# MoE block size raised from 64 to 128 tokens, with re-laid expert scratch buffers and a down projection that writes token-major rows straight into PSUM

A Trainium2 kernel in raw Bass, reviewed for correctness before it was run.

## The reference

~~~python
import math
import jax, jax.numpy as jnp
from jax import lax
import numpy as np
D_MODEL = 1024
BATCH = 1
SEQ = 512
DEPTH = 1
PLE_DIM = 256
ATTN_WIDTH = D_MODEL // 2
DIFF_HEADS = 4
DIFF_HEAD_DIM = ATTN_WIDTH // DIFF_HEADS // 2
CONV_WIDTH = D_MODEL // 2
CONV_KERNEL = 31
N_EXPERTS = 32
TOP_K = 4
EXPERT_FF = D_MODEL
SWIGLU_ALPHA = 1.702
SWIGLU_LIMIT = 7.0
Q_BLOCK = 128
MOE_BLOCK = 128
EPS = 1e-5
IN_COLS = 3 * ATTN_WIDTH + 2 * CONV_WIDTH + 2 * D_MODEL
kernel_name = "hybrid_diffattn_conformer_moe_ple"
def rms_norm(x, g):
    x32 = x.astype(jnp.float32)
    y = x32 * lax.rsqrt(jnp.mean(x32 * x32, axis=-1, keepdims=True) + EPS)
    return (y * g.astype(jnp.float32)).astype(x.dtype)
def layer_norm(x, g, b):
    x32 = x.astype(jnp.float32)
    mu = jnp.mean(x32, axis=-1, keepdims=True)
    xc = x32 - mu
    y = xc * lax.rsqrt(jnp.mean(xc * xc, axis=-1, keepdims=True) + EPS)
    return (y * g.astype(jnp.float32) + b.astype(jnp.float32)).astype(x.dtype)
def diff_attention(q, k, v, lam, lam_init, g_subln):
    B, S, _ = q.shape
    H, d = DIFF_HEADS, DIFF_HEAD_DIM
    q32 = q.reshape(B, S, H, 2, d).astype(jnp.float32)
    k32 = k.reshape(B, S, H, 2, d).astype(jnp.float32)
    v = v.reshape(B, S, H, 2 * d)
    scale = d ** -0.5
    kpos = jnp.arange(S)
    def block(i):
        q0 = i * Q_BLOCK
        qb = lax.dynamic_slice_in_dim(q32, q0, Q_BLOCK, axis=1)
        s = jnp.einsum('bqhcd,bkhcd->bhcqk', qb, k32) * scale
        qpos = q0 + jnp.arange(Q_BLOCK)
        s = jnp.where(qpos[:, None] >= kpos[None, :], s, -jnp.inf)
        pr = jax.nn.softmax(s, axis=-1)
        attn = pr[:, :, 0] - lam * pr[:, :, 1]
        return jnp.einsum('bhqk,bkhe->bqhe', attn.astype(v.dtype), v)
    o = lax.map(block, jnp.arange(S // Q_BLOCK))
    o = jnp.transpose(o, (1, 0, 2, 3, 4)).reshape(B, S, H, 2 * d)
    o = rms_norm(o, g_subln) * (1.0 - lam_init)
    return o.reshape(B, S, H * 2 * d)
def conformer_conv(c, w_dw, b_dw, g_ln, b_ln):
    z = c[..., :CONV_WIDTH] * jax.nn.sigmoid(c[..., CONV_WIDTH:])
    z = lax.conv_general_dilated(
        z, w_dw[:, None, :], window_strides=(1,),
        padding=[(CONV_KERNEL - 1, 0)],
        dimension_numbers=('NWC', 'WIO', 'NWC'),
        feature_group_count=CONV_WIDTH) + b_dw
    z = layer_norm(z, g_ln, b_ln)
    return jax.nn.silu(z)
def moe(u, w_router, b_router, w_gu, b_gu, w_down, b_down):
    B, S, D = u.shape
    N = B * S
    A = N * TOP_K
    xt = u.reshape(N, D)
    logits = (xt @ w_router + b_router).astype(jnp.float32)
    top_val, top_idx = lax.top_k(logits, TOP_K)
    gates = jax.nn.softmax(top_val, axis=-1).astype(xt.dtype)
    e_flat = top_idx.reshape(A)
    order = jnp.argsort(e_flat)
    e_sorted = e_flat[order]
    tok_sorted = order // TOP_K
    g_sorted = gates.reshape(A)[order]
    counts = jnp.bincount(e_flat, length=N_EXPERTS)
    start = jnp.cumsum(counts) - counts
    padded = (counts + MOE_BLOCK - 1) // MOE_BLOCK * MOE_BLOCK
    pend = jnp.cumsum(padded)
    pstart = pend - padded
    pos_sorted = pstart[e_sorted] + (jnp.arange(A) - start[e_sorted])
    n_blocks = -(-A // MOE_BLOCK) + N_EXPERTS
    R = n_blocks * MOE_BLOCK
    row_tok = jnp.zeros((R,), jnp.int32).at[pos_sorted].set(tok_sorted.astype(jnp.int32))
    row_gate = jnp.zeros((R,), xt.dtype).at[pos_sorted].set(g_sorted)
    block_expert = jnp.clip(
        jnp.searchsorted(pend, jnp.arange(n_blocks) * MOE_BLOCK, side='right'),
        0, N_EXPERTS - 1)
    def expert_block(args):
        e, rows = args
        xb = xt[rows]
        gu = xb @ w_gu[e] + b_gu[e]
        gate = jnp.minimum(gu[:, ::2], SWIGLU_LIMIT)
        lin = jnp.clip(gu[:, 1::2], -SWIGLU_LIMIT, SWIGLU_LIMIT)
        glu = gate * jax.nn.sigmoid(gate * SWIGLU_ALPHA)
        return ((lin + 1.0) * glu) @ w_down[e] + b_down[e]
    y = lax.map(expert_block, (block_expert, row_tok.reshape(n_blocks, MOE_BLOCK)))
    y = y.reshape(R, D) * row_gate[:, None]
    out = jnp.zeros((N, D), xt.dtype).at[row_tok].add(y)
    return out.reshape(B, S, D)
def setup_inputs(seed: int = 0) -> dict:
    key = jax.random.key(seed)
    ks = iter(jax.random.split(key, 32))
    def nrm(shape, fan_in):
        return jax.random.normal(next(ks), shape, jnp.float32) * (fan_in ** -0.5)
    def gain(shape):
        return 1.0 + 0.02 * jax.random.normal(next(ks), shape, jnp.float32)
    def small(shape, s=0.02):
        return s * jax.random.normal(next(ks), shape, jnp.float32)
    L, D, E, F = DEPTH, D_MODEL, N_EXPERTS, EXPERT_FF
    return {
        "x": jax.random.normal(next(ks), (BATCH, SEQ, D), jnp.float32),
        "p": jax.random.normal(next(ks), (DEPTH, BATCH, SEQ, PLE_DIM), jnp.float32),
        "g_mix": gain((L, D)),
        "w_in": nrm((L, D, IN_COLS), D),
        "lambda_q1": small((L, DIFF_HEAD_DIM), 0.1),
        "lambda_k1": small((L, DIFF_HEAD_DIM), 0.1),
        "lambda_q2": small((L, DIFF_HEAD_DIM), 0.1),
        "lambda_k2": small((L, DIFF_HEAD_DIM), 0.1),
        "g_subln": gain((L, 2 * DIFF_HEAD_DIM)),
        "w_attn_out": nrm((L, ATTN_WIDTH, D), ATTN_WIDTH),
        "w_dw": nrm((L, CONV_KERNEL, CONV_WIDTH), CONV_KERNEL),
        "b_dw": small((L, CONV_WIDTH)),
        "g_conv_ln": gain((L, CONV_WIDTH)),
        "b_conv_ln": small((L, CONV_WIDTH)),
        "w_conv_out": nrm((L, CONV_WIDTH, D), CONV_WIDTH),
        "w_o": nrm((L, D, D), D),
        "g_ffn": gain((L, D)),
        "w_router": nrm((L, D, E), D),
        "b_router": small((L, E), 0.01),
        "w_gate_up": nrm((L, E, D, 2 * F), D),
        "b_gate_up": small((L, E, 2 * F)),
        "w_down": nrm((L, E, F, D), F),
        "b_down": small((L, E, D)),
        "w_ple": nrm((L, PLE_DIM, D), PLE_DIM),
        "g_ple": gain((L, D)),
        "w_ple_gate": nrm((L, D, D), D),
        "g_final": gain((D,)),
    }
def reference(x, p, g_mix, w_in, lambda_q1, lambda_k1, lambda_q2, lambda_k2, g_subln,
              w_attn_out, w_dw, b_dw, g_conv_ln, b_conv_ln, w_conv_out, w_o, g_ffn,
              w_router, b_router, w_gate_up, b_gate_up, w_down, b_down,
              w_ple, g_ple, w_ple_gate, g_final):
    h = x
    splits = np.cumsum([ATTN_WIDTH, ATTN_WIDTH, ATTN_WIDTH, 2 * CONV_WIDTH, D_MODEL]).tolist()
    for i in range(DEPTH):
        u = rms_norm(h, g_mix[i])
        proj = u @ w_in[i]
        q, k, v, c_in, gate_a, gate_b = jnp.split(proj, splits, axis=-1)
        lam_init = 0.8 - 0.6 * math.exp(-0.3 * i)
        lam = (jnp.exp(jnp.sum(lambda_q1[i] * lambda_k1[i]).astype(jnp.float32))
               - jnp.exp(jnp.sum(lambda_q2[i] * lambda_k2[i]).astype(jnp.float32))
               + lam_init)
        a = diff_attention(q, k, v, lam, lam_init, g_subln[i]) @ w_attn_out[i]
        b = conformer_conv(c_in, w_dw[i], b_dw[i], g_conv_ln[i], b_conv_ln[i]) @ w_conv_out[i]
        m = jax.nn.sigmoid(gate_a) * a + jax.nn.sigmoid(gate_b) * b
        h = h + m @ w_o[i]
        h = h + moe(rms_norm(h, g_ffn[i]), w_router[i], b_router[i],
                    w_gate_up[i], b_gate_up[i], w_down[i], b_down[i])
        h = h + (p[i] @ w_ple[i]) * jax.nn.sigmoid(rms_norm(h, g_ple[i]) @ w_ple_gate[i])
    return rms_norm(h, g_final)
_drawn_inputs = setup_inputs
def setup_inputs(seed=0):
    import zlib
    import numpy as np
    out = dict(_drawn_inputs(seed))
    spreads = {}
    factors = {'b_conv_ln': 3.356,
     'b_gate_up': 6.061,
     'b_down': 6.936,
     'g_ple': 131.88,
     'g_final': 22.187,
     'g_conv_ln': 2.7,
     'g_subln': 2.771}
    for name, (base, spread) in spreads.items():
        noise = np.random.default_rng([zlib.crc32(name.encode()), seed]).standard_normal(out[name].shape)
        drawn = base * np.exp(spread * noise) if base else spread * noise
        out[name] = __import__('jax').numpy.asarray(drawn.astype(out[name].dtype))
    for name, factor in factors.items():
        out[name] = (out[name] * factor).astype(out[name].dtype)
    return out
~~~

## The kernel before

This version passed the check below.

Parts that the change does not touch are left out, as marked.

~~~python
from contextlib import ExitStack
import concourse.bass as bass
from concourse import mybir
F32 = mybir.dt.float32
I32 = mybir.dt.int32
U32 = mybir.dt.uint32
ALU = mybir.AluOpType
ACT = mybir.ActivationFunctionType
AX_X = mybir.AxisListType.X
P = 128
BANK = 512
EPS = 1e-5
NEG = -1e30
SLOTS = 6
BT = 64
def trunk_layer(nc, x, p, g_mix, w_in, lambda_q1, lambda_k1, lambda_q2, lambda_k2, g_subln,
                w_attn_out, w_dw, b_dw, g_conv_ln, b_conv_ln, w_conv_out, w_o, g_ffn,
                w_router, b_router, w_gate_up, b_gate_up, w_down, b_down,
                w_ple, g_ple, w_ple_gate, g_final, out):
    S, D = x.shape[1], x.shape[2]
    AW = w_attn_out.shape[1]
    CW = w_conv_out.shape[1]
    PLE = p.shape[3]
    E = w_router.shape[2]
    F = w_down.shape[2]
    TAPS = w_dw.shape[1]
    HD = g_subln.shape[1]
    H = AW // HD
    QD = HD // 2
    TOP = 4
    TB = S // P
    KD = D // P
    FT = F // P
    CT = CW // P
    PAD = TAPS - 1
    ZW = S + PAD + 2
    MAXB = 64
    SCALE = float(QD) ** -0.5
    LAM_INIT = 0.2
    ALPHA, LIMIT = 1.702, 7.0
    assert (S, D, AW, CW, E, F, H) == (512, 1024, 512, 512, 32, 1024, 4) and TB == 4
    x_t = x.rearrange("a (t q) d -> q (a t) d", q=P)
    p_t = p.rearrange("l a (t q) d -> q (l a t) d", q=P)
    out_t = out.rearrange("a (t q) d -> q (a t) d", q=P)
    u_rows = nc.dram_tensor("u_rows", (S, D), F32, kind="Internal").ap()
    sum_rows = nc.dram_tensor("sum_rows", (S + BT, D), F32, kind="Internal").ap()
    w_in_v = w_in.rearrange("l (k q) n -> q (l k) n", q=P)
    w_ao_v = w_attn_out.rearrange("l (k q) n -> q (l k) n", q=P)
    w_co_v = w_conv_out.rearrange("l (k q) n -> q (l k) n", q=P)
# ... lines 50 to 61 left out
    with ExitStack() as ctx:
        def sb(name, shape, dt=F32):
            return ctx.enter_context(nc.sbuf_tensor(name, shape, dt))
        def sem(name):
            return ctx.enter_context(nc.semaphore(name))
        ps = ctx.enter_context(nc.psum_tensor("ps", [P, 8, BANK], F32))
        ring = sb("ring", [P, SLOTS, 4096])
        X = sb("X", [P, TB * D])
        UT = sb("UT", [P, KD * S])
# ... lines 71 to 85 left out
        pple = R1[:, :].rearrange("p (t d) -> p t d", t=TB)
        v_sb = R2[:, 0:2048].rearrange("p (t n) -> p t n", t=TB)
        z = R2[:, 2048:2048 + CT * ZW].rearrange("p (t s) -> p t s", t=CT)
        C0 = 2048 + CT * ZW
        conv = R2[:, C0:C0 + 2048].rearrange("p (t s) -> p t s", t=CT)
        u_tok = R2[:, 0:4096].rearrange("p (t d) -> p t d", t=TB)
        ex = R4[:, 0:2048].rearrange("p (b c k) -> p b c k", b=2, c=2)
        a_T = R4[:, 2048:3072].rearrange("p (b s) -> p b s", b=2)
        sg = R4[:, 3072:5120].rearrange("p (t s) -> p t s", t=4)
        junk = R4[:, 0:D]
        xg = R4[0:BT, 0:1024]
        b_dn = R4[0:E, 0:1024]
        y_sb = R4[0:BT, 1024:2048]
        xT = R4[:, 2048:2560].rearrange("p (k n) -> p k n", k=KD)
        hT = R4[:, 2560:3072].rearrange("p (k n) -> p k n", k=FT)
        yT = R4[:, 3072:3584].rearrange("p (k n) -> p k n", k=KD)
        gl_b = R4[:, 3584:4096].rearrange("p (b t g n) -> p b t g n", b=2, t=2, g=2)
        gate_b = R4[:, 4096:4352].rearrange("p (b t n) -> p b t n", b=2, t=2)
        lin_b = R4[:, 4352:4608].rearrange("p (b t n) -> p b t n", b=2, t=2)
        sig_b = R4[:, 4608:4864].rearrange("p (b t n) -> p b t n", b=2, t=2)
        lg_b = R4[:, 4864:5120].rearrange("p (b t n) -> p b t n", b=2, t=2)
        q0 = C0
        def rt(n):
            nonlocal q0
            q0 += n
            return R2[:, q0 - n:q0]
        lg = rt(TB * E).rearrange("p (t e) -> p t e", t=TB)
        eq = rt(TB * TOP * E).rearrange("p (t k e) -> p t k e", t=TB, k=TOP)
        eqs = rt(TB * TOP * E).rearrange("p (t k e) -> p t k e", t=TB, k=TOP)
        mask = rt(TB * E).rearrange("p (t e) -> p t e", t=TB)
        slot = rt(TB * E).rearrange("p (t e) -> p t e", t=TB)
        big = rt(7 * E).rearrange("p (a e) -> p a e", a=7)
        assert q0 <= C0 + 2048
        oh_j = UT[:, 0:16 * BT].rearrange("p (t k j) -> p t k j", t=TB, k=TOP)
        oh_r = UT[:, 1024:4096].rearrange("p (t k a b) -> p t k a b", t=TB, k=TOP, a=3)
        ident = sb("ident", [P, P])
        ones = sb("ones", [P, P])
        before = sb("before", [P, P])
        cmask = sb("cmask", [P, P])
        iota = sb("iota", [P, BT])
        tokid = sb("tokid", [P, TB])
        spare = sb("spare", [BT, 1])
        gsub = sb("gsub", [P, HD])
        cvec = sb("cvec", [P, CT, TAPS + 3])
        bias = sb("bias", [P, E, FT, 2])
        bias_e = sb("bias_e", [P, FT, 2])
        b_rt = sb("b_rt", [P, E])
        w_rt = sb("w_rt", [P, KD, E])
# ... lines 134 to 149 left out
        topi = sb("topi", [P, TB, 8], U32)
        topf = sb("topf", [P, TB, TOP])
        gd = sb("gd", [P, TB, TOP])
        ge = sb("ge", [P, TB, TOP])
        gs = sb("gs", [P, TB])
        gr = sb("gr", [P, TB])
        gate = sb("gate", [P, TB, TOP])
        gdense = sb("gdense", [P, TB, E])
        gdT = R4[0:E, 2048:2560]
        nblk = sb("nblk", [P, E])
        cum = sb("cum", [P, E])
        startf = sb("startf", [P, E + 1])
        starti = sb("starti", [P, E + 1], I32)
        slk = sb("slk", [P, TB * TOP])
        sli = sb("sli", [P, TB * TOP], I32)
        slj = sb("slj", [P, 2, TB * TOP], I32)
        slf = sb("slf", [P, 2, TB * TOP])
        tabf = R4[0:BT, 2560:2688].rearrange("p (a b) -> p a b", a=2)
        inval = R4[0:BT, 2688:2752]
        gate_tab = sb("gate_tab", [BT, MAXB])
        from_tab = sb("from_tab", [BT, MAXB], I32)
        to_tab = sb("to_tab", [BT, MAXB], I32)
        from_c = sb("from_c", [BT, 1], I32)
        to_c = sb("to_c", [BT, 1], I32)
        gate_c = sb("gate_c", [BT, 1])
        x_in = sem("x_in")
        small_in = sem("small_in")
        gains_in = [sem("gain0_in"), sem("gain1_in")]
        p_in = sem("p_in")
        bdn_in = sem("bdn_in")
        ring_in = [sem(f"ring_in{s}") for s in range(SLOTS)]
        consts = sem("consts")
        zpad0 = sem("zpad0")
        dve_step = sem("dve_step")
# ... lines 184 to 242 left out
        ple_out = sem("ple_out")
        u_stored = sem("u_stored")
        sum_stored = sem("sum_stored")
        gathered = sem("gathered")
        scattered = sem("scattered")
        cols_ready = sem("cols_ready")
        x_turned = sem("x_turned")
        xT_ready = sem("xT_ready")
        gu_done = sem("gu_done")
        gu_read = sem("gu_read")
        gate_ready = sem("gate_ready")
        sig_ready = sem("sig_ready")
        h_ready = sem("h_ready")
        dve_block = sem("dve_block")
        down_done = sem("down_done")
        yT_ready = sem("yT_ready")
        y_turned = sem("y_turned")
        y_ready = sem("y_ready")
        y_free = sem("y_free")
        passed = {"pe": sem("pe_passed"), "pool": sem("pool_passed")}
        h2_in = sem("h2_in")
        pg = sem("pg")
        pg_sig = sem("pg_sig")
        h3_half = sem("h3_half")
        out_ready = sem("out_ready")
        out_stored = sem("out_stored")
        SMALL = 12 * 16
        multiplied = {"conv_a": (proj, 4), "conv_g": (proj, 8), "q": (proj, 12), "k": (proj, 16), "v": (proj, 20),
                      "ga0": (gates, 4), "gb0": (gates, 4), "ga1": (gates, 8), "gb1": (gates, 8),
# ... lines 272 to 282 left out
        GUC, DNC = 4, 2
# ... lines 284 to 293 left out
        def _(sp):
# ... lines 295 to 311 left out
            with sp.Fori(1, E) as e:
                first = sp.value_load(starti[0:1, bass.ds(e, 1)], min_val=1, max_val=MAXB - 1)
                for c in range(SLOTS):
                    if c < GUC:
                        sp.wait_ge(gu_done, first * GUC + (c + 1))
                    else:
                        sp.wait_ge(down_done, first * DNC + (c + 1 - GUC))
                    sp.dma_start(chunk_slot(c), expert_chunk(e, c)).then_inc(ring_in[c], 16)
            total = sp.value_load(starti[0:1, E:E + 1], min_val=1, max_val=MAXB - 1)
# ... lines 321 to 330 left out
        def _(pool):
            n = 0
            def link(ins):
# ... lines 334 to 336 left out
                pool.wait_ge(pool_step, n)
            nc.gpsimd.memset(ones[:, :], 1.0).then_inc(consts, 1)
            link(nc.gpsimd.memset(ident[:, :], 0.0))
            link(nc.gpsimd.memset(before[:, :], 1.0))
            link(nc.gpsimd.memset(cmask[:, :], 0.0))
            nc.gpsimd.affine_select(out=ident[:, :], in_=ident[:, :], compare_op=ALU.not_equal, fill=1.0,
                                    base=0, pattern=[[-1, P]], channel_multiplier=1).then_inc(consts, 1)
            nc.gpsimd.affine_select(out=before[:, :], in_=before[:, :], compare_op=ALU.is_gt, fill=0.0,
                                    base=0, pattern=[[1, P]], channel_multiplier=-1).then_inc(consts, 1)
            nc.gpsimd.affine_select(out=cmask[:, :], in_=cmask[:, :], compare_op=ALU.is_ge, fill=NEG,
                                    base=0, pattern=[[-1, P]], channel_multiplier=1).then_inc(consts, 1)
            nc.gpsimd.iota(iota[:, :], pattern=[[1, BT]], base=0, channel_multiplier=0,
                           allow_small_or_imprecise_dtypes=True).then_inc(consts, 1)
            nc.gpsimd.iota(tokid[:, :], pattern=[[P, TB]], base=0, channel_multiplier=1,
                           allow_small_or_imprecise_dtypes=True).then_inc(consts, 1)
            nc.gpsimd.iota(spare[:, :], pattern=[[0, 1]], base=S, channel_multiplier=1,
                           allow_small_or_imprecise_dtypes=True).then_inc(consts, 1)
            nc.gpsimd.memset(epsc[:, 0:1], EPS).then_inc(consts, 1)
            nc.gpsimd.memset(epsc[:, 1:2], EPS / (1.0 - LAM_INIT) ** 2).then_inc(consts, 1)
            nc.gpsimd.memset(z[:, :, 0:PAD], 0.0).then_inc(zpad0, 1)
            pool.wait_ge(normed, 2 * TB)
            nc.gpsimd.dma_start(u_rows.rearrange("(t q) d -> q t d", q=P), u_tok).then_inc(u_stored, 16)
            link(nc.gpsimd.memset(y_sb, 0.0))
            nc.gpsimd.dma_start(sum_rows[S:S + BT, :], y_sb).then_inc(sum_stored, 16)
            pool.wait_ge(sum_stored, 16)
            pool.wait_ge(base_ready, 2 * TB)
            nc.gpsimd.dma_start(sum_rows[0:S, :].rearrange("(t q) d -> q t d", q=P), x_sb)\
                .then_inc(sum_stored, 16)
            pool.wait_ge(u_stored, 16)
            pool.wait_ge(tables, 1)
            total = pool.value_load(starti[0:1, E:E + 1], min_val=1, max_val=MAXB - 1)
# ... lines 368 to 373 left out
            with pool.Fori(0, total) as b:
# ... lines 375 to 384 left out
                pool.wait_ge(cols_ready, b * 3 + 3)
                pool.wait_ge(y_ready, (b + 1) * 2)
                nc.gpsimd.sem_inc(passed["pool"], 1)
                nc.gpsimd.indirect_dma_start(out=sum_rows[:, :],
# ... lines 389 to 395 left out
        def _(act):
# ... lines 397 to 404 left out
            def load(dst, src):
                act.dma_start(dst, src).then_inc(small_in, 16)
            act.dma_start(gB[0][:, :], g_mix.to_broadcast([P, D])).then_inc(gains_in[0], 16)
            act.dma_start(gB[1][:, :], g_ffn.to_broadcast([P, D])).then_inc(gains_in[1], 16)
            load(R1[0:TAPS, 0:512], w_dw.rearrange("l j c -> (l j) c"))
            load(R1[TAPS:TAPS + 1, 0:512], b_dw)
# ... lines 411 to 417 left out
            load(w_rt[:, :, :], w_router.rearrange("l (k q) e -> q (l k) e", q=P))
            act.wait_ge(consts, 9)
            act.wait_ge(x_in, 16)
            for t in range(TB):
# ... lines 422 to 424 left out
            for t in range(TB):
                for h in range(2):
                    act.wait_ge(turned, 2 * t + h + 1)
                    nc.scalar.activation(uT[:, 4 * h:4 * h + 4, t * P:(t + 1) * P],
                                         ps[:, 4 + (2 * t + h) % 4, :].rearrange("p (k s) -> p k s", k=4),
                                         ACT.Copy).then_inc(turned_out, 1)
            act.wait_ge(zpad0, 1)
            for i in range(20):
# ... lines 433 to 459 left out
            def turned_a(i):
                w = (i % TB + 1) * P
                act.wait_ge(a_turned, i + 1)
                if i >= 2:
                    act.wait_ge(pv, i - 1)
                nc.scalar.activation(a_T[:, i % 2, 0:w], ps[:, i % 2, 0:w], ACT.Copy).then_inc(a_out, 1)
            def results(i):
                h, t = i // TB, i % TB
                act.wait_ge(pv, i + 1)
                nc.scalar.activation(o_tok[:, t, h * HD:(h + 1) * HD], ps[:, 2, (i % 4) * P:(i % 4 + 1) * P],
                                     ACT.Copy).then_inc(o_cp, 1)
                act.wait_ge(o_cp, i + 1)
                nc.scalar.activation(ps[:, 2, (i % 4) * P:(i % 4 + 1) * P],
                                     o_tok[:, t, h * HD:(h + 1) * HD],
                                     ACT.Square, accum_out=oss[:, t, h:h + 1]).then_inc(o_sq, 1)
            NI = H * TB
# ... lines 476 to 496 left out
            for h in range(H):
                act.wait_ge(o_turned, h + 1)
                nc.scalar.activation(o_T[:, h, :], ps[:, h, :], ACT.Copy).then_inc(o_out, 1)
            for k in range(KD):
                b = 4 * ((k + 1) % 2)
# ... lines 502 to 508 left out
            for t in range(TB):
# ... lines 510 to 513 left out
                for h in range(2):
                    act.wait_ge(turned, 8 + 2 * t + h + 1)
                    nc.scalar.activation(uT[:, 4 * h:4 * h + 4, t * P:(t + 1) * P],
                                         ps[:, 4 + (2 * t + h) % 4, :].rearrange("p (k s) -> p k s", k=4),
                                         ACT.Copy).then_inc(turned_out, 1)
            act.dma_start(gB[0][:, :], g_ple.to_broadcast([P, D])).then_inc(gains_in[0], 16)
            act.wait_ge(normed, 2 * TB)
            act.dma_start(gB[1][:, :], row(g_final).to_broadcast([P, D])).then_inc(gains_in[1], 16)
            act.dma_start(b_dn, b_down.rearrange("l e d -> (l e) d")).then_inc(bdn_in, 16)
            act.wait_ge(top_ready, 1)
            nc.scalar.activation(ge[:, :, :], gd[:, :, :], ACT.Exp).then_inc(gexp, 1)
            for k in range(PLE // P):
                act.wait_ge(ptr, k + 1)
                nc.scalar.activation(pT[:, k, :], ps[:, 2 + k, :], ACT.Copy).then_inc(pT_out, 1)
            for i in range(2 * TB):
                act.wait_ge(ple_mm, i + 1)
                nc.scalar.activation(pple[:, i // 2, (i % 2) * 512:(i % 2 + 1) * 512], ps[:, 4 + i % 2, :],
                                     ACT.Copy).then_inc(ple_out, 1)
            act.wait_ge(gd_turned, 1)
            nc.scalar.activation(gdT, ps[0:E, 6, :], ACT.Copy).then_inc(gdT_out, 1)
            act.wait_ge(tables, 1)
            total = act.value_load(starti[0:1, E:E + 1], min_val=1, max_val=MAXB - 1)
            with act.Fori(0, total) as b:
                act.wait_ge(x_turned, b + 1)
                nc.scalar.activation(xT, ps[:, 4, :].rearrange("p (k n) -> p k n", k=KD), ACT.Copy)\
                    .then_inc(xT_ready, 1)
                for c in range(GUC):
                    act.wait_ge(gate_ready, b * GUC + c + 1)
                    nc.scalar.activation(sig_b[:, c % 2], gate_b[:, c % 2], ACT.Sigmoid, scale=ALPHA)\
                        .then_inc(sig_ready, 1)
                act.wait_ge(down_done, b * DNC + 2 * DNC)
                nc.scalar.activation(yT, ps[:, 5, :].rearrange("p (k n) -> p k n", k=KD), ACT.Copy)\
                    .then_inc(yT_ready, 1)
                act.wait_ge(cols_ready, b * 3 + 3)
                act.wait_ge(y_free, b + 1)
                act.wait_ge(y_turned, b + 1)
                for h in range(2):
                    nc.scalar.activation(y_sb[:, h * 512:(h + 1) * 512], ps[0:BT, 6 + h, :], ACT.Copy,
                                         scale=gate_c[:, 0:1]).then_inc(y_ready, 1)
            act.wait_ge(h2_in, 16)
            for t in range(TB):
                link(nc.scalar.activation(junk, x_sb[:, t, :], ACT.Square, accum_out=ss[:, t:t + 1]))
            nc.scalar.activation(rs[:, :], ss[:, :], ACT.Sqrt, bias=epsc[:, 0:1], scale=1.0 / D)\
                .then_inc(roots, 1)
            for t in range(TB):
                for h in range(2):
                    act.wait_ge(turned, 16 + 2 * t + h + 1)
                    nc.scalar.activation(uT[:, 4 * h:4 * h + 4, t * P:(t + 1) * P],
                                         ps[:, 4 + (2 * t + h) % 4, :].rearrange("p (k s) -> p k s", k=4),
                                         ACT.Copy).then_inc(turned_out, 1)
            for i in range(2 * TB):
                act.wait_ge(pg, i + 1)
# ... lines 566 to 574 left out
        def _(dve):
# ... lines 576 to 581 left out
            def norm(src, dst, g):
                for t in range(TB):
                    nc.vector.scalar_tensor_tensor(dst[:, t, :], src[:, t, :], rr[:, t:t + 1], g[:, :],
                                                   ALU.mult, ALU.mult).then_inc(normed, 1)
            dve.wait_ge(roots, 1)
            dve.wait_ge(gains_in[0], 16)
# ... lines 588 to 602 left out
            for t in range(CT):
                dve.wait_ge(z_ready, t + 1)
                nc.vector.tensor_scalar(conv[:, t, :], z[:, t, 0:S], cvec[:, t, 0:1],
                                        cvec[:, t, TAPS:TAPS + 1], ALU.mult, ALU.add).then_inc(conv_tap, 1)
            with dve.Fori(1, TAPS) as j:
                for t in range(CT):
                    dve.wait_ge(conv_tap, j * CT + (t + 1 - CT))
                    nc.vector.scalar_tensor_tensor(conv[:, t, :], z[:, t, bass.ds(j, S)],
                                                   cvec[:, t, bass.ds(j, 1)], conv[:, t, :],
                                                   ALU.mult, ALU.add).then_inc(conv_tap, 1)
            dve.wait_ge(conv_tap, TAPS * CT)
            dve.wait_ge(lam_exp, 1)
# ... lines 615 to 627 left out
            def mix(i):
# ... lines 629 to 634 left out
                nc.vector.scalar_tensor_tensor(ex[:, b, 0, 0:w], ex[:, b, 1, 0:w], nrl[:, b:b + 1],
                                               ex[:, b, 0, 0:w], ALU.mult, ALU.add).then_inc(mixed, 1)
            NI = H * TB
            for i in range(NI + 1):
# ... lines 639 to 650 left out
            for t in range(CT):
                nc.vector.tensor_tensor(conv[:, t, :], conv[:, t, :], ex[:, 0, 1, :], ALU.mult).then_inc(conv_n, 1)
            dve.wait_ge(o_root, 1)
            link(nc.vector.reciprocal(orr[:, :, :], ors[:, :, :]))
# ... lines 655 to 659 left out
            for t in range(CT):
                dve.wait_ge(conv_ready, t + 1)
                link(nc.vector.tensor_scalar(conv[:, t, :], conv[:, t, :], cvec[:, t, TAPS + 1:TAPS + 2],
                                             cvec[:, t, TAPS + 2:TAPS + 3], ALU.mult, ALU.add))
                nc.vector.tensor_tensor(conv[:, t, :], conv[:, t, :], sg[:, t, :], ALU.mult).then_inc(conv_out, 1)
            for k in range(KD):
                b = 4 * ((k + 1) % 2)
# ... lines 667 to 673 left out
            for t in range(TB):
# ... lines 675 to 681 left out
                nc.vector.scalar_tensor_tensor(u_tok[:, t, :], x_sb[:, t, :], rr[:, t:t + 1], gB[1][:, :],
                                               ALU.mult, ALU.mult).then_inc(normed, 1)
            dve.wait_ge(logits, 1)
            link(nc.vector.tensor_tensor(lg, ps[:, 0, 0:TB * E].rearrange("p (t e) -> p t e", t=TB),
# ... lines 686 to 691 left out
            for t in range(TB):
                link(nc.vector.max_index(topi[:, t, :], top[:, t, :], lg[:, t, :]))
            link(nc.vector.tensor_copy(topf[:, :, :], topi[:, :, 0:TOP]))
            for t in range(TB):
                link(nc.vector.tensor_tensor(eq[:, t], iota[:, 0:E].unsqueeze(1).to_broadcast([P, TOP, E]),
                                             topf[:, t, :].unsqueeze(2).to_broadcast([P, TOP, E]),
                                             ALU.is_equal))
            nc.vector.tensor_reduce(mask, eq.rearrange("p t k e -> p t e k"), AX_X, ALU.add)\
                .then_inc(mask_ready, 1)
            dve.wait_ge(gexp, 1)
            link(nc.vector.tensor_reduce(gs[:, :], ge[:, :, :], AX_X, ALU.add))
            link(nc.vector.reciprocal(gr[:, :], gs[:, :]))
            link(nc.vector.tensor_tensor(gate[:, :, :], ge[:, :, :],
                                         gr[:, :].unsqueeze(2).to_broadcast([P, TB, TOP]), ALU.mult))
            for t in range(TB):
                link(nc.vector.tensor_tensor(eqs[:, t], eq[:, t],
                                             gate[:, t, :].unsqueeze(2).to_broadcast([P, TOP, E]), ALU.mult))
            nc.vector.tensor_reduce(gdense[:, :, :], eqs.rearrange("p t k e -> p t e k"), AX_X, ALU.add)\
                .then_inc(gd_ready, 1)
            dve.wait_ge(gd_ready, 1)
            dve.wait_ge(counts, 1)
            cnt = ps[:, 1, TB * E:(TB + 1) * E]
            for a in range(7):
                nc.vector.tensor_scalar(big[:, a, :], cnt, float(BT * (a + 1)), None, ALU.is_gt)\
                    .then_inc(dve_step, 1)
            n += 7
            dve.wait_ge(dve_step, n)
            link(nc.vector.tensor_reduce(nblk[:, :], big.rearrange("p a e -> p e a"), AX_X, ALU.add))
            link(nc.vector.tensor_scalar(nblk[:, :], nblk[:, :], 1.0, None, ALU.add))
            link(nc.vector.memset(startf[:, 0:1], 0.0))
            link(nc.vector.tensor_tensor_scan(startf[:, 1:E + 1], ones[:, 0:E], nblk[:, :], 0.0, ALU.mult, ALU.add))
            link(nc.vector.tensor_copy(starti[:, :], startf[:, :]))
            for t in range(TB):
                link(nc.vector.scalar_tensor_tensor(slot[:, t, :], startf[:, 0:E], float(BT),
                                                    ps[:, 1, t * E:(t + 1) * E], ALU.mult, ALU.add))
            for t in range(TB):
                link(nc.vector.tensor_tensor(eqs[:, t], eq[:, t],
                                             slot[:, t, :].unsqueeze(1).to_broadcast([P, TOP, E]), ALU.mult))
            link(nc.vector.tensor_reduce(slk[:, :].rearrange("p (t k) -> p t k", t=TB), eqs, AX_X, ALU.add))
            link(nc.vector.tensor_copy(sli[:, :], slk[:, :]))
            link(nc.vector.tensor_scalar(slj[:, 0, :], sli[:, :], BT - 1, None, ALU.bitwise_and))
            link(nc.vector.tensor_scalar(slj[:, 1, :], sli[:, :], 6, None, ALU.logical_shift_right))
            link(nc.vector.tensor_copy(slf[:, :, :], slj[:, :, :]))
            dve.wait_ge(turned_out, 16)
            nj = TB * TOP
            link(nc.vector.tensor_tensor(oh_j.rearrange("p t k j -> p (t k) j"),
                                         iota[:, :].unsqueeze(1).to_broadcast([P, nj, BT]),
                                         slf[:, 0, :].unsqueeze(2).to_broadcast([P, nj, BT]), ALU.is_equal))
            link(nc.vector.tensor_tensor(oh_r[:, :, :, 2, :].rearrange("p t k b -> p (t k) b"),
                                         iota[:, :].unsqueeze(1).to_broadcast([P, nj, BT]),
                                         slf[:, 1, :].unsqueeze(2).to_broadcast([P, nj, BT]), ALU.is_equal))
            link(nc.vector.tensor_tensor(oh_r[:, :, :, 1, :].rearrange("p t k b -> p (t k) b"),
                                         oh_r[:, :, :, 2, :].rearrange("p t k b -> p (t k) b"),
                                         gate[:, :, :].rearrange("p t k -> p (t k)").unsqueeze(2)
                                         .to_broadcast([P, nj, BT]), ALU.mult))
            for t in range(TB):
                nc.vector.tensor_scalar(oh_r[:, t, :, 0, :], oh_r[:, t, :, 2, :], tokid[:, t:t + 1], None, ALU.mult)\
                    .then_inc(onehots, 1)
            dve.wait_ge(table, 1)
            tab = ps[0:BT, 7, 0:3 * MAXB].rearrange("p (a b) -> p a b", a=3)
            link(nc.vector.tensor_copy(tabf[:, 0, :], tab[:, 0, :]))
            link(nc.vector.tensor_copy(gate_tab[:, :], tab[:, 1, :]))
            link(nc.vector.tensor_scalar(inval, tab[:, 2, :], -1.0, 1.0, ALU.mult, ALU.add))
            link(nc.vector.scalar_tensor_tensor(tabf[:, 1, :], inval, spare[:, 0:1], tabf[:, 0, :],
                                                ALU.mult, ALU.add))
            link(nc.vector.tensor_copy(from_tab[:, :], tabf[:, 0, :]))
            nc.vector.tensor_copy(to_tab[:, :], tabf[:, 1, :]).then_inc(tables, 1)
            for i in range(2 * TB):
                dve.wait_ge(bdn, i + 1)
                xs = x_sb[:, i // 2, (i % 2) * 512:(i % 2 + 1) * 512]
                nc.vector.tensor_tensor(xs, xs, ps[:, 2 + i % 2, :], ALU.add).then_inc(base_ready, 1)
            dve.wait_ge(tables, 1)
            nc.vector.sem_inc(gu_read, GUC)
            with dve.Fori(0, E) as e:
                first = dve.value_load(starti[0:1, bass.ds(e, 1)], min_val=0, max_val=MAXB - 1)
                last = dve.value_load(starti[0:1, bass.ds(e + 1, 1)], min_val=1, max_val=MAXB - 1)
                nc.vector.tensor_copy(bias_e[:, :, :], bias[:, bass.ds(e, 1), :, :]
                                      .rearrange("p a i g -> p (a i) g")).then_inc(setup_out, 1)
                with dve.Fori(first, last) as b:
                    for c in range(GUC):
# ... lines 772 to 776 left out
                        nc.vector.tensor_tensor(gl_b[:, o], g4,
                                                bias_e[:, 2 * c:2 * c + 2, :].unsqueeze(3)
                                                .to_broadcast([P, 2, 2, BT]), ALU.add).then_inc(gu_read, 1)
                        dve.wait_ge(gu_read, b * GUC + (c + 1 + GUC))
                        nc.vector.tensor_scalar(gate_b[:, o], gl_b[:, o, :, 0, :], LIMIT, None, ALU.min)\
# ... lines 782 to 786 left out
                        nc.vector.scalar_tensor_tensor(lg_b[:, o], lin_b[:, o], 1.0, gate_b[:, o],
                                                       ALU.add, ALU.mult).then_inc(dve_block, 1)
                        dve.wait_ge(dve_block, b * (2 * GUC) + 2 * c + 2)
                        dve.wait_ge(sig_ready, b * GUC + c + 1)
# ... lines 791 to 804 left out
            for t in range(TB):
# ... lines 806 to 808 left out
                nc.vector.scalar_tensor_tensor(u_tok[:, t, :], x_sb[:, t, :], rr[:, t:t + 1], gB[1][:, :],
                                               ALU.mult, ALU.mult).then_inc(out_ready, 1)
        @block.tensor
        def _(pe):
            def mm(o, a, b, start, stop, **kw):
                return nc.tensor.matmul(o, a, b, start=start, stop=stop, **kw)
            def arrived(name):
# ... lines 816 to 823 left out
            def weights(name, k):
                n = 8 if k == KD else k
                return flat(slot_of(name)[:, 0:n * (4096 // n)], n)
            pe.wait_ge(consts, 9)
            pe.wait_ge(small_in, SMALL)
            for t in range(CT):
# ... lines 830 to 836 left out
            for i in range(2 * TB):
                if i % 2 == 0:
                    pe.wait_ge(normed, i // 2 + 1)
                if i >= 4:
                    pe.wait_ge(turned_out, i - 3)
                turn_rows(x_sb, i)
            pe.wait_ge(turned_out, 8)
            pe.wait_ge(setup_out, 2)
            for i in range(20):
# ... lines 846 to 859 left out
            NI = H * TB
# ... lines 861 to 949 left out
            def turn_u(t):
                pe.wait_ge(normed, TB + t + 1)
                for i in (2 * t, 2 * t + 1):
                    if i >= 4:
                        pe.wait_ge(turned_out, 8 + i - 3)
                    turn_rows(u_tok, i)
            pe.wait_ge(m_ready, KD)
# ... lines 957 to 960 left out
            turn_u(TB - 1)
            pe.wait_ge(turned_out, 16)
            pe.wait_ge(h1_half, 2 * TB)
            for t in range(TB):
# ... lines 965 to 996 left out
            pe.wait_ge(onehots, TB)
            tab = ps[0:BT, 7, 0:3 * MAXB]
            for i in range(TB * TOP):
                t, k = i // TOP, i % TOP
                last = mm(tab, oh_j[:, t, k, :], oh_r[:, t, k, :, :].rearrange("p a b -> p (a b)"),
                          i == 0, i == TB * TOP - 1)
            last.then_inc(table, 1)
            pe.wait_ge(gdT_out, 1)
            pe.wait_ge(bdn_in, 16)
            for i in range(2 * TB):
                t, h = i // 2, i % 2
                if i >= 2:
                    pe.wait_ge(base_ready, i - 1)
                mm(ps[:, 2 + h, :], gdT[:, t * P:(t + 1) * P], b_dn[:, h * 512:(h + 1) * 512], True, True)\
                    .then_inc(bdn, 1)
            pe.wait_ge(tables, 1)
            pe.wait_ge(base_ready, 2 * TB)
            pe.wait_ge(ple_out, 2 * TB)
            def turn_x():
                for k in range(KD):
                    last = nc.tensor.transpose(ps[:, 4, k * BT:(k + 1) * BT], xg[:, k * P:(k + 1) * P],
                                               ident[0:BT, 0:BT])
                last.then_inc(x_turned, 1)
            nc.tensor.sem_inc(gu_done, GUC)
            nc.tensor.sem_inc(down_done, DNC)
            pe.wait_ge(gathered, 16)
            turn_x()
            with pe.Fori(0, E) as e:
                first = pe.value_load(starti[0:1, bass.ds(e, 1)], min_val=0, max_val=MAXB - 1)
                end = pe.value_load(starti[0:1, bass.ds(e + 1, 1)], min_val=1, max_val=MAXB - 1)
                with pe.Fori(first, end) as b:
                    pe.wait_ge(xT_ready, b + 1)
                    for c in range(GUC):
                        pe.wait_ge(ring_in[c], (e + (uses[c] + 1)) * 16)
                        pe.wait_ge(gu_read, b * GUC + (c + 1))
                        w = chunk_slot(c)
                        for tg in range(4):
                            t, g = tg // 2, tg % 2
                            for j in range(KD):
                                last = mm(ps[:, c, tg * BT:(tg + 1) * BT],
                                          w[:, j, t * 2 * P + g:(t + 1) * 2 * P:2], xT[:, j, :],
                                          j == 0, j == KD - 1)
                        last.then_inc(gu_done, 1)
                    for c in range(2):
                        pe.wait_ge(ring_in[GUC + c], (e + (uses[GUC + c] + 1)) * 16)
                        w = chunk_slot(GUC + c)
                        for j in range(4):
                            i = 4 * c + j
                            if i % 2 == 0:
                                pe.wait_ge(h_ready, b * GUC + (i // 2 + 1))
                            for k in range(KD):
                                last = mm(ps[:, 5, k * BT:(k + 1) * BT], w[:, j, k * P:(k + 1) * P],
                                          hT[:, i, :], i == 0 and k == 0, i == FT - 1, skip_group_check=True)
                        last.then_inc(down_done, 1)
                    pe.wait_ge(gathered, (b + 2) * 16)
                    nc.tensor.sem_inc(passed["pe"], 1)
                    turn_x()
                    pe.wait_ge(consts, 9)
                    pe.wait_ge(yT_ready, b + 1)
                    for k in range(KD):
                        last = nc.tensor.transpose(ps[0:BT, 6 + k // 4, (k % 4) * P:(k % 4 + 1) * P],
                                                   yT[:, k, :], ident[:, :])
                    last.then_inc(y_turned, 1)
            for i in range(2 * TB):
                if i % 2 == 0:
                    pe.wait_ge(normed, 2 * TB + i // 2 + 1)
                if i >= 4:
                    pe.wait_ge(turned_out, 16 + i - 3)
                turn_rows(u_tok, i)
            pe.wait_ge(turned_out, 24)
            for i in range(2 * TB):
                t, h = i // 2, i % 2
                if i < 2:
                    pe.wait_ge(ring_in[h], 16 * (uses[h] + E + 1))
                if i >= 4:
                    pe.wait_ge(pg_sig, i - 3)
                w = flat(ring[:, h, :], KD)
                for j in range(KD):
                    last = mm(ps[:, i % 4, :], uT[:, j, t * P:(t + 1) * P], w[:, j, :], j == 0, j == KD - 1)
                last.then_inc(pg, 1)
_INS = ["x", "p", "g_mix", "w_in", "lambda_q1", "lambda_k1", "lambda_q2", "lambda_k2", "g_subln",
# ... lines 1078 to 1080 left out
def kernel(**inputs):
# ... lines 1082 to 1086 left out
    for name in _INS:
        a = np.ascontiguousarray(inputs[name])
        arrays[f"in_{name}"] = a
        args.append(nc.dram_tensor(f"in_{name}", a.shape, mybir.dt.from_np(a.dtype), kind="ExternalInput").ap())
    out = nc.dram_tensor("out_rows", inputs["x"].shape, F32, kind="ExternalOutput").ap()
# ... lines 1092 to 1095 left out
~~~

## The change

The change doubles the expert block to 128 tokens, so that most experts need one block and every matmul uses the full array width. MAXB, the routing tables, the one-hots and the expert scratch views in R4 and R2 are resized to match. The down projection now takes hT as the stationary operand and 512-column slices of w_down as the moving one, so its result lands token-major in banks 6 and 7. The yT copy and the eight transposes back disappear, and a new semaphore, y_read, guards reuse of those two banks.

~~~diff
--- before.py
+++ after.py
@@ -11,9 +11,9 @@
 BANK = 512
 EPS = 1e-5
 NEG = -1e30
 SLOTS = 6
-BT = 64
+BT = P
 def trunk_layer(nc, x, p, g_mix, w_in, lambda_q1, lambda_k1, lambda_q2, lambda_k2, g_subln,
                 w_attn_out, w_dw, b_dw, g_conv_ln, b_conv_ln, w_conv_out, w_o, g_ffn,
                 w_router, b_router, w_gate_up, b_gate_up, w_down, b_down,
                 w_ple, g_ple, w_ple_gate, g_final, out):
@@ -33,9 +33,9 @@
     FT = F // P
     CT = CW // P
     PAD = TAPS - 1
     ZW = S + PAD + 2
-    MAXB = 64
+    MAXB = S * TOP // BT + E
     SCALE = float(QD) ** -0.5
     LAM_INIT = 0.2
     ALPHA, LIMIT = 1.702, 7.0
     assert (S, D, AW, CW, E, F, H) == (512, 1024, 512, 512, 32, 1024, 4) and TB == 4
@@ -95,16 +95,13 @@
         junk = R4[:, 0:D]
         xg = R4[0:BT, 0:1024]
         b_dn = R4[0:E, 0:1024]
         y_sb = R4[0:BT, 1024:2048]
-        xT = R4[:, 2048:2560].rearrange("p (k n) -> p k n", k=KD)
-        hT = R4[:, 2560:3072].rearrange("p (k n) -> p k n", k=FT)
-        yT = R4[:, 3072:3584].rearrange("p (k n) -> p k n", k=KD)
-        gl_b = R4[:, 3584:4096].rearrange("p (b t g n) -> p b t g n", b=2, t=2, g=2)
-        gate_b = R4[:, 4096:4352].rearrange("p (b t n) -> p b t n", b=2, t=2)
-        lin_b = R4[:, 4352:4608].rearrange("p (b t n) -> p b t n", b=2, t=2)
-        sig_b = R4[:, 4608:4864].rearrange("p (b t n) -> p b t n", b=2, t=2)
-        lg_b = R4[:, 4864:5120].rearrange("p (b t n) -> p b t n", b=2, t=2)
+        xT = R4[:, 2048:3072].rearrange("p (k n) -> p k n", k=KD)
+        hT = R4[:, 3072:4096].rearrange("p (k n) -> p k n", k=FT)
+        gl_b = R4[:, 4096:5120].rearrange("p (b t g n) -> p b t g n", b=2, t=2, g=2)
+        gate_b, lin_b, sig_b, lg_b = (R2[:, 4096 + 512 * i:4608 + 512 * i].rearrange("p (b t n) -> p b t n", b=2, t=2)
+                                      for i in range(4))
         q0 = C0
         def rt(n):
             nonlocal q0
             q0 += n
@@ -113,12 +110,12 @@
         eq = rt(TB * TOP * E).rearrange("p (t k e) -> p t k e", t=TB, k=TOP)
         eqs = rt(TB * TOP * E).rearrange("p (t k e) -> p t k e", t=TB, k=TOP)
         mask = rt(TB * E).rearrange("p (t e) -> p t e", t=TB)
         slot = rt(TB * E).rearrange("p (t e) -> p t e", t=TB)
-        big = rt(7 * E).rearrange("p (a e) -> p a e", a=7)
+        big = rt((TB - 1) * E).rearrange("p (a e) -> p a e", a=TB - 1)
         assert q0 <= C0 + 2048
         oh_j = UT[:, 0:16 * BT].rearrange("p (t k j) -> p t k j", t=TB, k=TOP)
-        oh_r = UT[:, 1024:4096].rearrange("p (t k a b) -> p t k a b", t=TB, k=TOP, a=3)
+        oh_r = R2[:, 0:16 * 3 * MAXB].rearrange("p (t k a b) -> p t k a b", t=TB, k=TOP, a=3)
         ident = sb("ident", [P, P])
         ones = sb("ones", [P, P])
         before = sb("before", [P, P])
         cmask = sb("cmask", [P, P])
@@ -163,10 +160,10 @@
         slk = sb("slk", [P, TB * TOP])
         sli = sb("sli", [P, TB * TOP], I32)
         slj = sb("slj", [P, 2, TB * TOP], I32)
         slf = sb("slf", [P, 2, TB * TOP])
-        tabf = R4[0:BT, 2560:2688].rearrange("p (a b) -> p a b", a=2)
-        inval = R4[0:BT, 2688:2752]
+        tabf = R4[0:BT, 2560:2560 + 2 * MAXB].rearrange("p (a b) -> p a b", a=2)
+        inval = R4[0:BT, 2688:2688 + MAXB]
         gate_tab = sb("gate_tab", [BT, MAXB])
         from_tab = sb("from_tab", [BT, MAXB], I32)
         to_tab = sb("to_tab", [BT, MAXB], I32)
         from_c = sb("from_c", [BT, 1], I32)
@@ -254,10 +251,9 @@
         sig_ready = sem("sig_ready")
         h_ready = sem("h_ready")
         dve_block = sem("dve_block")
         down_done = sem("down_done")
-        yT_ready = sem("yT_ready")
-        y_turned = sem("y_turned")
+        y_read = sem("y_read")
         y_ready = sem("y_ready")
         y_free = sem("y_free")
         passed = {"pe": sem("pe_passed"), "pool": sem("pool_passed")}
         h2_in = sem("h2_in")
@@ -534,23 +530,22 @@
             act.wait_ge(tables, 1)
             total = act.value_load(starti[0:1, E:E + 1], min_val=1, max_val=MAXB - 1)
             with act.Fori(0, total) as b:
                 act.wait_ge(x_turned, b + 1)
-                nc.scalar.activation(xT, ps[:, 4, :].rearrange("p (k n) -> p k n", k=KD), ACT.Copy)\
+                nc.scalar.activation(xT, ps[:, 4:6, :].rearrange("p a (k n) -> p (a k) n", n=BT), ACT.Copy)\
                     .then_inc(xT_ready, 1)
                 for c in range(GUC):
                     act.wait_ge(gate_ready, b * GUC + c + 1)
                     nc.scalar.activation(sig_b[:, c % 2], gate_b[:, c % 2], ACT.Sigmoid, scale=ALPHA)\
                         .then_inc(sig_ready, 1)
-                act.wait_ge(down_done, b * DNC + 2 * DNC)
-                nc.scalar.activation(yT, ps[:, 5, :].rearrange("p (k n) -> p k n", k=KD), ACT.Copy)\
-                    .then_inc(yT_ready, 1)
                 act.wait_ge(cols_ready, b * 3 + 3)
                 act.wait_ge(y_free, b + 1)
-                act.wait_ge(y_turned, b + 1)
+                act.wait_ge(down_done, b * DNC + 2 * DNC)
                 for h in range(2):
                     nc.scalar.activation(y_sb[:, h * 512:(h + 1) * 512], ps[0:BT, 6 + h, :], ACT.Copy,
                                          scale=gate_c[:, 0:1]).then_inc(y_ready, 1)
+                act.wait_ge(y_ready, b * 2 + 2)
+                nc.scalar.sem_inc(y_read, 2)
             act.wait_ge(h2_in, 16)
             for t in range(TB):
                 link(nc.scalar.activation(junk, x_sb[:, t, :], ACT.Square, accum_out=ss[:, t:t + 1]))
             nc.scalar.activation(rs[:, :], ss[:, :], ACT.Sqrt, bias=epsc[:, 0:1], scale=1.0 / D)\
@@ -710,12 +705,12 @@
                 .then_inc(gd_ready, 1)
             dve.wait_ge(gd_ready, 1)
             dve.wait_ge(counts, 1)
             cnt = ps[:, 1, TB * E:(TB + 1) * E]
-            for a in range(7):
+            for a in range(TB - 1):
                 nc.vector.tensor_scalar(big[:, a, :], cnt, float(BT * (a + 1)), None, ALU.is_gt)\
                     .then_inc(dve_step, 1)
-            n += 7
+            n += TB - 1
             dve.wait_ge(dve_step, n)
             link(nc.vector.tensor_reduce(nblk[:, :], big.rearrange("p a e -> p e a"), AX_X, ALU.add))
             link(nc.vector.tensor_scalar(nblk[:, :], nblk[:, :], 1.0, None, ALU.add))
             link(nc.vector.memset(startf[:, 0:1], 0.0))
@@ -729,22 +724,22 @@
                                              slot[:, t, :].unsqueeze(1).to_broadcast([P, TOP, E]), ALU.mult))
             link(nc.vector.tensor_reduce(slk[:, :].rearrange("p (t k) -> p t k", t=TB), eqs, AX_X, ALU.add))
             link(nc.vector.tensor_copy(sli[:, :], slk[:, :]))
             link(nc.vector.tensor_scalar(slj[:, 0, :], sli[:, :], BT - 1, None, ALU.bitwise_and))
-            link(nc.vector.tensor_scalar(slj[:, 1, :], sli[:, :], 6, None, ALU.logical_shift_right))
+            link(nc.vector.tensor_scalar(slj[:, 1, :], sli[:, :], BT.bit_length() - 1, None, ALU.logical_shift_right))
             link(nc.vector.tensor_copy(slf[:, :, :], slj[:, :, :]))
-            dve.wait_ge(turned_out, 16)
+            dve.wait_ge(u_stored, 16)
             nj = TB * TOP
             link(nc.vector.tensor_tensor(oh_j.rearrange("p t k j -> p (t k) j"),
                                          iota[:, :].unsqueeze(1).to_broadcast([P, nj, BT]),
                                          slf[:, 0, :].unsqueeze(2).to_broadcast([P, nj, BT]), ALU.is_equal))
             link(nc.vector.tensor_tensor(oh_r[:, :, :, 2, :].rearrange("p t k b -> p (t k) b"),
-                                         iota[:, :].unsqueeze(1).to_broadcast([P, nj, BT]),
-                                         slf[:, 1, :].unsqueeze(2).to_broadcast([P, nj, BT]), ALU.is_equal))
+                                         iota[:, 0:MAXB].unsqueeze(1).to_broadcast([P, nj, MAXB]),
+                                         slf[:, 1, :].unsqueeze(2).to_broadcast([P, nj, MAXB]), ALU.is_equal))
             link(nc.vector.tensor_tensor(oh_r[:, :, :, 1, :].rearrange("p t k b -> p (t k) b"),
                                          oh_r[:, :, :, 2, :].rearrange("p t k b -> p (t k) b"),
                                          gate[:, :, :].rearrange("p t k -> p (t k)").unsqueeze(2)
-                                         .to_broadcast([P, nj, BT]), ALU.mult))
+                                         .to_broadcast([P, nj, MAXB]), ALU.mult))
             for t in range(TB):
                 nc.vector.tensor_scalar(oh_r[:, t, :, 0, :], oh_r[:, t, :, 2, :], tokid[:, t:t + 1], None, ALU.mult)\
                     .then_inc(onehots, 1)
             dve.wait_ge(table, 1)
@@ -1013,11 +1008,12 @@
             pe.wait_ge(base_ready, 2 * TB)
             pe.wait_ge(ple_out, 2 * TB)
             def turn_x():
                 for k in range(KD):
-                    last = nc.tensor.transpose(ps[:, 4, k * BT:(k + 1) * BT], xg[:, k * P:(k + 1) * P],
-                                               ident[0:BT, 0:BT])
+                    last = nc.tensor.transpose(ps[:, 4 + k // 4, (k % 4) * BT:(k % 4 + 1) * BT],
+                                               xg[:, k * P:(k + 1) * P], ident[:, :])
                 last.then_inc(x_turned, 1)
+            nc.tensor.sem_inc(y_read, 2)
             nc.tensor.sem_inc(gu_done, GUC)
             nc.tensor.sem_inc(down_done, DNC)
             pe.wait_ge(gathered, 16)
             turn_x()
@@ -1043,21 +1039,17 @@
                         for j in range(4):
                             i = 4 * c + j
                             if i % 2 == 0:
                                 pe.wait_ge(h_ready, b * GUC + (i // 2 + 1))
-                            for k in range(KD):
-                                last = mm(ps[:, 5, k * BT:(k + 1) * BT], w[:, j, k * P:(k + 1) * P],
-                                          hT[:, i, :], i == 0 and k == 0, i == FT - 1, skip_group_check=True)
+                            for k in range(2):
+                                if i == 0 and k == 0:
+                                    pe.wait_ge(y_read, b * 2 + 2)
+                                last = mm(ps[:, 6 + k, :], hT[:, i, :], w[:, j, k * BANK:(k + 1) * BANK],
+                                          i == 0, i == FT - 1)
                         last.then_inc(down_done, 1)
                     pe.wait_ge(gathered, (b + 2) * 16)
                     nc.tensor.sem_inc(passed["pe"], 1)
                     turn_x()
-                    pe.wait_ge(consts, 9)
-                    pe.wait_ge(yT_ready, b + 1)
-                    for k in range(KD):
-                        last = nc.tensor.transpose(ps[0:BT, 6 + k // 4, (k % 4) * P:(k % 4 + 1) * P],
-                                                   yT[:, k, :], ident[:, :])
-                    last.then_inc(y_turned, 1)
             for i in range(2 * TB):
                 if i % 2 == 0:
                     pe.wait_ge(normed, 2 * TB + i // 2 + 1)
                 if i >= 4:
~~~

## The check

The check is the build for the chip, then a run in the instruction-level simulator with its race detector on. The run must end, and the outputs must be finite and agree with the reference within bounds. The ways it can end:

A. it passes
B. a data race: two accesses to the same memory (SBUF, PSUM or DRAM) that nothing orders, a PSUM bank conflict among them
C. a semaphore race: a wait that different increments can meet, or an increment or clear that is not ordered with a wait and can change what the wait sees
D. deadlock or hang: instructions wait on each other for ever, whether the build finds the cycle, the simulator stops, or the run times out
E. NaN or inf turns up in an output or on the way
F. wrong values: finite, but they differ from the reference by more than the check allows
G. a read of memory that was never written or still holds another tile's data, or an access out of bounds
H. the build refuses the kernel: no space, an operand or instruction that the hardware rules do not allow, or a check of the builder such as low-precision accumulation
I. the chip stops the program with an error

## The review, before the run

**Block arithmetic: safe.** MAXB = 2048/128 + 32 = 48. At most 512 tokens reach one expert, so one plus three comparisons (128, 256, 384) gives up to 4 blocks. The sum over experts stays at or below 47, which fits `max_val=MAXB - 1`. The prefetched column `total` is below 48. Mask 127 and shift 7 match BT. The `spare` ids run 512..639 and sum_rows has 640 rows.

**SBUF views.**
- oh_j takes UT[0:2048] and oh_r takes R2[0:2304].
- oh_r now overlaps u_tok. `dve.wait_ge(u_stored, 16)` covers the DMA that reads u_tok.
- The PE transposes of u_tok, and the uT accesses under oh_j, finish before `logits`. PE waits `turned_out, 16` before the router matmuls, and DVE has waited for `logits`.
- gate_b to lg_b take R2[4096:6144], over lg, eq, eqs, mask, slot and big. PE's read of mask precedes `counts`; the rest are DVE's own.
- tabf ends at 2656 and inval at 2736. ACT waits `tables` before xT overwrites them.
- Net SBUF growth is about 64 bytes per partition (iota +256, three tables −192).

**PSUM.**
- Gate/up fills 4×128 = 512 columns, one bank per chunk.
- x transposes fill banks 4 and 5, and the copy's (a k) order matches `4 + k // 4`.
- Down accumulates one group in bank 6 and one in bank 7. First use follows `gdT_out` and `tables`.

**y_read counts.** PE adds 2 and ACT adds 2 per block, after `act.wait_ge(y_ready, b * 2 + 2)`. PE's wait `b * 2 + 2` therefore means blocks 0..b−1 have been read. ACT's increment for b follows down_done for b, so no later increment can meet an earlier wait. No cycle appears: ACT's y step for b−1 needs only PE's earlier down work and pool's earlier iterations.

**Maths.** `hT[:, i, :]` against `w[:, j, k * BANK:(k + 1) * BANK]` contracts over f and yields [token, d]. gate_c then scales per partition, as wanted. Empty slots have gate 0 and land on distinct spare rows.

**Least trusted: xg against junk after the last block.** PE prefetches one block too many. In the last trip it waits `gathered, (b + 2) * 16` and runs `turn_x()`, which reads xg = R4[0:128, 0:1024].

Before the change, the y transposes followed that `turn_x()` on PE. ACT waited `y_turned` before its y copies. The chain y_ready, scatter, h2_in therefore carried "the last turn_x is done" to ACT.

Now ACT waits only `down_done, b * DNC + 2 * DNC`, which PE signals before `turn_x()`. With total = 32:
- ACT's loop waits x_turned only up to 32, while the extra prefetch raises it to 33.
- ACT then passes `act.wait_ge(h2_in, 16)` and writes `junk` = R4[:, 0:1024], exactly xg's bytes.
- Nothing shown makes h2_in depend on x_turned 33. It follows the scatters, which follow y_ready, which follows down_done.
- `passed["pe"]` is raised before `turn_x()`, so it could not prove the read finished either.

The final gather's write into xg had the same cover through PE and may have lost it too. Two DMA latencies usually separate these events, so values would come out right. It is still a PE read against an ACT write with no ordering edge. The Trainium skill's page "Trainium Architecture — The Big Picture" says engines run independently and synchronise only through semaphores. A race detector should object even when the timing is kind.

Earlier trips are safe. Pool must see x_turned before refilling xg, and ACT waits `x_turned, b + 1` before overwriting xT.

The remaining doubt is in the omitted pool and SP tails, which could wait for x_turned. The old code gave them no reason to. Omitted lines with a literal 64 or 256 might fail at build.

Chances: A 0.18, B 0.66, C 0.04, D 0.02, E 0.01, F 0.03, G 0.02, H 0.03, I 0.01.

Forecast: B.

## The result

The version failed with a data race.

~~~text
RaceCondition: Single-core race (core 0)
WRITE(R4) without proper synchronization with prior op READ(R4) which is PE instruction #6043, but this WRITE is only synchronized with PE instructions through #6042.
Prior Instruction I-2762 :  PE Matmult out=[dt.float32@ps_set+2048:[[4096, 128], [1, 128]]] in=[dt.float32@ident_set:[[128, 128], [1, 128]], dt.float32@R4_set:[[5120, 128], [1, 128]]] start_tensor_calc=True stop_tensor_calc=True is_transpose=True tile_size=(128, 128) tile_position=(0, 0) 
Current Instruction I-727 : ACT Activation wait:S[h2_in]>=16 out=[dt.float32@R4_set:[[5120, 128], [1, 1024]], dt.float32@ss_set:[[4, 128], [1, 1]]] in=[dt.float32@X_set:[[4096, 128], [1, 1024]], 0, 1, 0] func=ActivationFunctionType.Square  update:S[act_step]++1
~~~

## The repair

A later version passed the same check. Against the failing version:

~~~diff
--- before.py
+++ after.py
@@ -540,18 +540,19 @@
                 act.wait_ge(cols_ready, b * 3 + 3)
                 act.wait_ge(y_free, b + 1)
                 act.wait_ge(down_done, b * DNC + 2 * DNC)
                 for h in range(2):
                     nc.scalar.activation(y_sb[:, h * 512:(h + 1) * 512], ps[0:BT, 6 + h, :], ACT.Copy,
                                          scale=gate_c[:, 0:1]).then_inc(y_ready, 1)
                 act.wait_ge(y_ready, b * 2 + 2)
                 nc.scalar.sem_inc(y_read, 2)
             act.wait_ge(h2_in, 16)
+            act.wait_ge(x_turned, total + 1)
             for t in range(TB):
                 link(nc.scalar.activation(junk, x_sb[:, t, :], ACT.Square, accum_out=ss[:, t:t + 1]))
             nc.scalar.activation(rs[:, :], ss[:, :], ACT.Sqrt, bias=epsc[:, 0:1], scale=1.0 / D)\
                 .then_inc(roots, 1)
             for t in range(TB):
                 for h in range(2):
                     act.wait_ge(turned, 16 + 2 * t + h + 1)
                     nc.scalar.activation(uT[:, 4 * h:4 * h + 4, t * P:(t + 1) * P],
                                          ps[:, 4 + (2 * t + h) % 4, :].rearrange("p (k s) -> p k s", k=4),
~~~

## Why

**The two sides.** The write is ACT's `nc.scalar.activation(junk, x_sb[:, t, :], ACT.Square, ...)` after the expert loop. `junk` is `R4[:, 0:D]`, which is columns 0 to 1023. The tool prints that output as 1024 columns of R4, with the wait on `h2_in`.

The read is a PE transpose with R4 as input and output at offset 2048 in `ps`. With 512 columns per bank, that is bank 4, column 0. It is the k = 0 transpose of `turn_x()`, which reads `xg[:, 0:128]`. `xg` is `R4[0:BT, 0:1024]`, and with BT = 128 it covers exactly the bytes of `junk`.

**Which `turn_x()`.** PE calls it once before the loop and once in each of the `total` block trips, so `x_turned` ends at total + 1. ACT's loop waits `x_turned, b + 1` for b = 0 to total − 1, so it learns of the first `total` calls only. The one left over is the prefetch in the last trip.

**Why the edge vanished.** In PE code order the last trip runs:
- the down matmuls, whose last one raises `down_done`;
- the wait on `gathered`;
- `nc.tensor.sem_inc(passed["pe"], 1)`;
- `turn_x()`.

Before the change, the transposes of `yT` came after that and raised `y_turned`. ACT waited `y_turned, b + 1` in its own stream. In the last trip that wait put ACT behind the extra `turn_x()`, as a side effect of waiting for y.

The change makes the down projection token-major, so the transposes and `y_turned` go. ACT's y copies now wait for `down_done`, which PE raises before `turn_x()`. After its loop ACT waits only for `h2_in` before the first `junk` write, and that wait did not cover the read.

The message agrees: the write is ordered with PE through #6042, and the read is #6043. In code order the array instruction just before the first transpose is the last down matmul, so #6042 may be that one. The message does not say.

**The repair.** It is one line, `act.wait_ge(x_turned, total + 1)`, placed after the `h2_in` wait and before the first `junk` write. The increment sits on the last of the eight transposes. The Trainium skill's page "TensorE: Matmul & The Clock Gate" says matmuls start and end in program order, so that increment covers all eight reads. The value total + 1 is reached only when the extra prefetch ends. PE's waits printed in the last trip need nothing from ACT's tail; the last of them before `turn_x()` is on `gathered`.

This is a real ordering edge, so it cures the race rather than hiding it. All other lines in the repair's diff are unchanged context. The doubled block, the new views, MAXB = 48, `y_read` and the new down projection all stand in the passing version.

**Not settled.** The lines that raise `h2_in` and the pool's handling of the last gather are left out. Whether that gather's write into `xg` had also lost its order with `junk` is therefore not shown. The new wait would cover it, because PE waits for `gathered` before `turn_x()`. Dropping the extra `turn_x()` in the last trip, or moving `junk` to bytes that nothing else is using, would be other ways to remove this pair's conflict (not run).

## On a chip

On the printed code this pair would do no harm on a chip. The extra prefetch lands in banks 4 and 5, ACT never copies it to `xT`, PE's own later `turn_rows` calls follow it, and nothing printed reads what is written to `junk`. This rests on the code alone, was not run on a chip, and would not hold if the last prefetch were used.

## The review in hindsight

The review chose B and named the exact pair. The deciding step was counting both sides of one semaphore, "ACT's loop waits x_turned only up to 32, while the extra prefetch raises it to 33", together with naming the deleted wait that had covered the difference.

Two details are weaker than they look. It says "The chain y_ready, scatter, h2_in therefore carried" the old order. No chain was needed: ACT itself waited `y_turned, b + 1` in the old loop, and PE raised that after `turn_x()`.

It also rests its view that values come out right on timing: "Two DMA latencies usually separate these events". The firmer reason is in the code: the last prefetch is never copied out of banks 4 and 5, and `junk` is only a scratch output.

Its remark that the final gather may have lost its cover too is neither confirmed nor refuted by the message.

## What to carry to other kernels

When a change deletes a stage and its semaphore, list everything the old wait ordered, including work the producer had issued earlier in its stream, and find a new edge for each item. A loop that prefetches one trip ahead and does not skip the last prefetch signals once more than its consumer waits, so check which edge orders any later reuse of the prefetch buffer after that last prefetch. The race detector here objected even though the prefetched data is thrown away.
